# A change to a kernel

A Trainium2 kernel in Tile. Each change is traced through the code before it is run; then its result is given, and at the end why.

## The inputs

From the reference program:

~~~python
D_MODEL = 1024
BATCH = 1
SEQ = 512
DEPTH = 2
CHUNK = 64
N_META = 16
N_HEADS_A = 8
HEAD_DIM = 64
D_A = N_HEADS_A * HEAD_DIM
N_IDX_HEADS = 8
IDX_DIM = HEAD_DIM
TOPK_MAX = 256
POOL_WINDOWS = (2, 4, 8, 16)
N_POOL_GROUPS = len(POOL_WINDOWS)
D_B = D_MODEL // 2
POOL_GROUP_DIM = D_B // N_POOL_GROUPS
Q_BLOCK = 128
ROPE_THETA = 10000.0
EPS = 1e-6
NEG_INF = -1e30
IN_WIDTHS = (D_A, HEAD_DIM, HEAD_DIM, D_A, D_B, D_B, N_IDX_HEADS * IDX_DIM, IDX_DIM, N_IDX_HEADS, 2 * D_MODEL)
D_IN = sum(IN_WIDTHS)
kernel_name = 'hybrid_dsa_pool_gated_block'
_drawn_inputs = setup_inputs
def setup_inputs(seed: int = 0) -> dict:
    key = jax.random.key(seed)
    ks = jax.random.split(key, 12)
    def nrm(k, shape, scale):
        return scale * jax.random.normal(k, shape, jnp.float32)
    return {
        'x': nrm(ks[0], (BATCH, SEQ, D_MODEL), 1.0),
        'meta_tokens': nrm(ks[1], (N_META, D_MODEL), 1.0),
        'norm_gain': 1.0 + nrm(ks[2], (DEPTH, D_MODEL), 0.05),
        'w_in': nrm(ks[3], (DEPTH, D_MODEL, D_IN), D_MODEL ** -0.5),
        'q_norm_gain': 1.0 + nrm(ks[4], (DEPTH, HEAD_DIM), 0.05),
        'k_norm_gain': 1.0 + nrm(ks[5], (DEPTH, HEAD_DIM), 0.05),
        'pool_w': nrm(ks[6], (DEPTH, N_POOL_GROUPS, POOL_GROUP_DIM, POOL_GROUP_DIM), POOL_GROUP_DIM ** -0.5),
        'pool_b': nrm(ks[7], (DEPTH, D_B), 0.02),
        'pool_scale': 1.0 + nrm(ks[8], (DEPTH, D_B), 0.1),
        'w_branch_a': nrm(ks[9], (DEPTH, D_A, D_MODEL), D_A ** -0.5),
        'w_branch_b': nrm(ks[10], (DEPTH, D_B, D_MODEL), D_B ** -0.5),
        'w_out': nrm(ks[11], (DEPTH, D_MODEL, D_MODEL), D_MODEL ** -0.5),
    }
def setup_inputs(seed=0):
    import zlib
    import numpy as np
    out = dict(_drawn_inputs(seed))
    spreads = {}
    factors = {'q_norm_gain': 8.0, 'k_norm_gain': 8.0, 'pool_b': 6.016}
    for name, (base, spread) in spreads.items():
        noise = np.random.default_rng([zlib.crc32(name.encode()), seed]).standard_normal(out[name].shape)
        drawn = base * np.exp(spread * noise) if base else spread * noise
        out[name] = jnp.asarray(drawn.astype(out[name].dtype))
    for name, factor in factors.items():
        out[name] = (out[name] * factor).astype(out[name].dtype)
    return out
~~~

## The kernel

This version passes the check below. Parts that the changes do not touch are left out, as marked.

~~~python
from collections import deque
from contextlib import ExitStack, nullcontext
import concourse.bass as bass
import concourse.tile as tile
from concourse import mybir
from concourse._compat import with_exitstack
F32 = mybir.dt.float32
F32R = mybir.dt.float32r
AF = mybir.ActivationFunctionType
OP = mybir.AluOpType
AX = mybir.AxisListType
D = 1024
KT = D // 128
T = 528
NM = 16
NH = 8
HD = 64
EPS = 1e-6
BIG = 1e30
TAKEN = -3e38
IDX_SCALE = (NH ** -0.5) * (HD ** -0.5)
TOK = [(0, 16), (16, 128), (144, 128), (272, 128), (400, 128)]
HB = 272
NCOL = 968
LB = 6
PB = 4
R_ATT = (1.95, 1.7)
FULL = 1.0
# ... lines 29 to 35 stand in the diff
QN = 2
R_IDX = 3
UF = 2
QI = 3
LEAD = 5
NK = [144, 272, 400, 528]
KPARTS = [[(0, 144)], [(0, 272)], [(0, 400)], [(0, 272), (272, 256)]]
KV = 200
class Metered:
    def __init__(self, engine, cost):
        self.engine, self.cost, self.us = engine, cost, 0.0
    def __getattr__(self, name):
# ... lines 48 to 70 left out
def tile_block(ctx: ExitStack, tc: tile.TileContext, x, meta, w_in, pool_w, w_a, w_b, w_out, rows, hgain, c_tab, out):
    nc = tc.nc
    act, gp = nc.scalar, nc.gpsimd
    pe, dve = Metered(nc.tensor, pe_cost), Metered(nc.vector, dve_cost)
    one = ctx.enter_context(tc.tile_pool(name="one", bufs=1))
    wpool = ctx.enter_context(tc.tile_pool(name="wpool", bufs=2))
    tmp = ctx.enter_context(tc.tile_pool(name="tmp", bufs=2))
# ... lines 78 to 82 left out
    def bank(tag, dt=F32):
        return psum.tile([128, 512], dt, tag=tag, name=tag, bufs=BANKS[tag])
# ... lines 85 to 89 left out
    for l in range(2):
        wi = w_rows(w_in[l], 0, w_in.shape[2])
        keep |= {len(chunks), len(chunks) + 2}
        chunks.append([(wi[:, :, 2176:2432], 0)])
        plain.add(len(chunks))
        chunks.append([(wi[:, :, 512:640], 0), (wi[:, :, 2688:2816], 128)])
        mb = [3784, 4040, 4296, 4552]
        order = [2432, 1664, 1920, 1408, 1152, 0, 640, 896, 256]
        chunks += [[(wi[:, :, c:c + 256], 0)] for c in order]
# ... lines 99 to 104 left out
    W = {"load": 0, "prep": 0, "use": 0}
    raws, ready = {}, {}
    def w_place():
        c = W["load"]
        W["load"] += 1
        kt = chunks[c][0][0].shape[1]
        raws[c] = [wpool.tile([128, kt // 2, 2048 // kt], F32, tag="raw", name="raw", bufs=4) for s in range(2)]
        return c
    def w_fetch(c, s):
        kt = chunks[c][0][0].shape[1]
        for src, o in chunks[c]:
            nc.sync.dma_start(raws[c][s][:, :, o:o + src.shape[2]], src[:, s * kt // 2:(s + 1) * kt // 2, :])
    def w_load():
        if W["load"] < len(chunks):
            c = w_place()
            for s in range(2):
                w_fetch(c, s)
# ... lines 122 to 130 left out
    def w_prep_enqueue(casts_first=False, after=None):
        c = W["prep"]
        if c >= len(chunks):
            return
        W["prep"] += 1
# ... lines 136 to 149 left out
        def high(s):
            his[s] = split(0)
            act.copy(his[s], raws[c][s])
        def low(s):
            dve.tensor_sub(split(1), raws[c][s], f(his[s]))
            if s == 1 and c not in keep:
                del raws[c]
                w_load()
# ... lines 158 to 176 left out
        elif c in by_dma:
            prep_q.extend((lambda: minus(0), lambda: minus(1), lambda: plus(0)))
            if c in metas:
                prep_q.append(lambda: meta_queries(metas[c], raws[c]))
            prep_q.append(lambda: plus(1))
        else:
            prep_q.extend((lambda: high(0), second, lambda: low(1)))
    def mixed_prep(c):
        r0, r1 = raws[c]
        blk = {"a11": r0[:, :, 0:128], "a21": r0[:, :, 128:256], "a12": r1[:, :, 0:128], "a22": r1[:, :, 128:256]}
        src = {"a11": "a11", "a12": "a12", "a22": "a22", "s3": "a11", "s2": "s2", "s1": "a21", "s4": "a12"}
        ops = ready[c]
        def hi(n):
            t = w_tile().rearrange("p (s k e) -> p s k e", s=2, k=4)
            ops[n] = t
            act.copy(t[:, 0], blk[src[n]])
        def lo(n):
            dve.tensor_sub(ops[n][:, 1], blk[src[n]], f(ops[n][:, 0]))
# ... lines 195 to 202 left out
        def i2():
# ... lines 204 to 207 left out
            mix(dve, "a21", "a21", "a22", OP.add)
# ... lines 209 to 223 left out
        def i8():
            lo("a22")
            del raws[c]
            w_load()
# ... lines 228 to 237 left out
    def chunk(ahead=True):
        flush_prep()
        c = W["use"]
        W["use"] += 1
        if ahead:
            w_prep_enqueue()
        return ready.pop(c)
# ... lines 245 to 248 left out
    def later(fn, n=2):
        pend.append((count[0] + n, fn))
# ... lines 251 to 266 left out
    def group_done():
        count[0] += 1
        due = [p for p in pend if p[0] <= count[0]]
        for p in due:
            pend.remove(p)
        for p in due:
            p[1]()
        if prep_q and hold[0]:
            hold[0] -= 1
            prep_one()
        half_done()
        spare[0] += FULL * (pe.us - seen[0]) - (dve.us - seen[1])
        spare[0] = min(spare[0], CAP)
        seen[0], seen[1] = pe.us, dve.us
        while spare[0] > 0 and sel:
            before = dve.us
            try:
                next(sel[0])
            except StopIteration:
                sel.popleft()
            spare[0] -= dve.us - before
        seen[1] = dve.us
    def flush():
        while pend:
            pend.popleft()[1]()
    def drain():
        while fill:
            pump()
    consts = one.tile([128, NCOL], F32, name="consts")
    par = one.tile([32, 128], F32, name="par")
    start = one.tile([128, 2, D], F32, tag="D", name="start")
    junk, mt = start[:, 0, :], start[:16, 1, :]
    dma = nc.sync.dma_start
# ... lines 300 to 308 stand in the diff
                      c_tab[64:, 328:].rearrange("p (s t d) -> p s t d", s=2, t=5)[:, :, 1, :])
# ... lines 310 to 317 stand in the diff
    dve.tensor_copy(idle[:, :256], f(idle[:, :256]))
    def spin(n):
        ps = bank("d")
# ... lines 321 to 339 stand in the diff
    hmask = consts[:, 320:328]
    ctab = consts[:, 328:648].rearrange("p (t d) -> p t d", t=5)
    stab = consts[:, 648:968].rearrange("p (t d) -> p t d", t=5)
# ... lines 343 to 349 stand in the diff
    dram = ctx.enter_context(tc.tile_pool(name="dram", bufs=1, space=bass.MemoryType.DRAM))
    KK = one.tile([128, 2, T], F32R, name="KK")
    KI = {}
    V = one.tile([128, 4, 64], F32, name="V")
    VM = one.tile([16, 64], F32, name="VM")
    wab = one.tile([128, 3, NH], F32, name="wab")
    wsg = one.tile([128, 3, NH], F32, name="wsg")
    Cg = one.tile([128, 5, 64], F32, name="Cg")
    Sg = one.tile([128, 5, 64], F32, name="Sg")
    BV = one.tile([128, 4, 2, 64], F32, name="BV")
    RQ = one.tile([128, 4, NH], F32, name="RQ")
    qm = one.tile([128, NH, 16], F32R, name="qm")
    NR = one.tile([128, 4, NH], F32, name="NR")
    def small(n, name):
        return tmp.tile([128, n], F32, tag=f"sm{n}", name=name, bufs=6)
    def sheet(n, name):
        if n > HB:
            return tmp.tile([128, 544], F32, tag="L", name=name, bufs=LB)
        return tmp.tile([128, HB], F32, tag="tt", name=name, bufs=6)
    def tables(l, keys):
        if keys:
            gk = tmp.tile([128, 64], F32, tag="gk", name="gk", bufs=1)
            gp.tensor_scalar(gk, gains[:, 1, l], -0.125, None, op0=OP.mult)
        g = gk if keys else gains[:, 0, l]
        def bc(g):
            return g[:, None, :].to_broadcast([128, 5, 64])
        def sw(g):
            return g.rearrange("p (a d) -> p a d", a=2)[:, None, ::-1, :].to_broadcast([128, 5, 2, 32])
        s4 = stab.rearrange("p t (a d) -> p t a d", a=2)
        gp.tensor_tensor(Cg, ctab, bc(g), op=OP.mult)
        gp.tensor_tensor(Sg.rearrange("p t (a d) -> p t a d", a=2), s4, sw(g), op=OP.mult)
    def inv_rms(o, i, eng=gp):
        half = mhalf[:o.shape[0], :1].to_broadcast(list(o.shape))
        if i is not None:
            eng.tensor_scalar(o, i, EPS, None, op0=OP.add)
        return gp.tensor_tensor(o, o, half, op=OP.pow).ins
    hhi = one.tile([128, KT, T], F32R, name="hhi")
    hlo = one.tile([128, KT, T], F32R, name="hlo")
    H = hhi, hlo
    NF = [None]
    NM = []
    def norm_cols(l, rstd, tiles):
        a, b = TOK[tiles[0]][0], sum(TOK[tiles[-1]])
        rb = bank("a")
        for t in tiles:
            s, m = TOK[t]
            pe.transpose(rb[:, s - a:s - a + m], rstd[:m, t:t + 1].to_broadcast([m, 128]), ident[:m, :m])
        if a == 0:
            NF[0] = [one.tile([128, 4, T], F32, tag=tag, name="nf") for tag in ("Ahi", "Alo")]
        def column(k):
            dve.scalar_tensor_tensor(NF[0][k // 4][:, k % 4, a:b], RES[0][:, k, a:b],
                                     parT[:, l * 8 + k:l * 8 + k + 1], rb[:, :b - a], op0=OP.mult, op1=OP.mult)
        return column
    def norm_half(l, hf, rstd, lag=1, pool=(1, 3, 5, 7), done=False):
        a, n = (0, HB) if hf == 0 else (HB, T - HB)
        column = (lambda k: None) if done else norm_cols(l, rstd, (0, 1, 2) if hf == 0 else (3, 4))
        nf = [NF[0][k // 4][:, k % 4, a:a + n] for k in range(KT)]
        for k in range(KT + lag):
            if k < KT:
                column(k)
                end = act.copy(hhi[:, k, a:a + n], nf[k])
            if k >= lag:
                j = k - lag
                (gp if j in pool else dve).tensor_sub(hlo[:, j, a:a + n], nf[j], f(hhi[:, j, a:a + n]))
        return end.ins
    def by_columns(ps, n, passes):
        for p, (h, w) in enumerate(passes):
            for k in range(KT):
                j = slice(32 * (k % 4), 32 * (k % 4) + 32)
                pe.matmul(ps[j, :n], h(k), w(k), start=p == 0 and k < 4, stop=p == len(passes) - 1 and k >= 4,
                          skip_group_check=True)
    def meta_sum(ps, n, then):
        part = tmp.tile([128, HB], F32, tag="tt", name="part", bufs=6)
        act.copy(part[:, :n], ps[:, :n])
        def add():
            total = bank("a")
            pe.matmul(total[:16, :n], fold[:, :16], part[:, :n], start=True, stop=True)
            then(total)
        later(add, 1)
    def meta_queries(g, raw):
        ps = bank("d")
        by_columns(ps, 256, [(lambda k: NM[k // 4][:, k % 4, :], lambda k: raw[k // 4][:, k % 4, :])])
        dst = qm[:, 4 * g:4 * g + 4, :]
        later(lambda: meta_sum(ps, 256, lambda total: q_post(0, total, True, dst, g)), 1)
    def tok_group(t, w):
        e = 256
        s, m = TOK[t]
        ps = bank("d")
        for h in H:
            for k in range(KT):
                pe.matmul(ps[:m, :e], h[:, k, s:s + m], w[0][k][:, :e], start=k == 0 and h is hhi, stop=False)
                if h is hlo and k == 3:
                    half_done()
        for k in range(KT):
            pe.matmul(ps[:m, :e], hhi[:, k, s:s + m], w[1][k][:, :e], start=False, stop=k == KT - 1)
        return ps
    def plain_mm(ps, t, k, raw):
        s, m = TOK[t]
        pe.matmul(ps[:m, :KV], NF[0][k // 4][:, k % 4, s:s + m], raw[k // 4][:, k % 4, :KV], start=k == 0,
# ... lines 449 to 456 stand in the diff
        return pss
    def plain_group(t, raw):
        ps = bank("d")
        for k in range(KT):
            plain_mm(ps, t, k, raw)
            if k == 3:
                half_done()
        return ps
    def dense(w, mt_, a, n, rhs=H, kt=KT, late=False):
        ps = bank("d")
        c = slice(mt_ * 128, (mt_ + 1) * 128)
        steps = [(w[0], r, k) for k in range(kt) for r in rhs] + [(w[1], rhs[0], k) for k in range(kt)]
        if late:
            steps.sort(key=lambda e: e[2] == kt - 1 if late == "k" else e[1] is rhs[1])
        parts = max(n * kt // 1024, 1)
        for e, (ww, r, k) in enumerate(steps):
            pe.matmul(ps[:, :n], ww[k][:, c], r[:, k, a:a + n], start=e == 0, stop=e == len(steps) - 1)
            if (e + 1) % (len(steps) // parts) == 0 and e + 1 < len(steps):
                (group_done if (e + 1) * 4 // len(steps) == 2 and parts == 4 else half_done)()
        return ps
    def swapped(ap, h):
        return ap.rearrange("p (h a d) -> p h a d", h=h, a=2)[:, :, ::-1, :]
    def kv_post(l, t, ps):
        s, m = TOK[t]
        p2 = ps[:m, :256].rearrange("p (g c) -> p g c", g=2)[:, :, 0:64]
# ... lines 482 to 490 stand in the diff
        for g, (C, S) in enumerate(((Cg, Sg), (ctab, stab))):
            dve.tensor_tensor(v1[:, g], p2[:, g], C[:m, t], op=OP.mult)
            dve.tensor_tensor(t2[:m, 64 * g:64 * g + 64].rearrange("p (a d) -> p a d", a=2),
# ... lines 494 to 508 stand in the diff
                for h in range(NH):
                    dve.tensor_scalar(BV[:, h // 2, h % 2, :], rp[:, :64], hmask[:, h:h + 1], None, op0=OP.mult)
            later(meta_values, 3)
        gp.tensor_tensor(t1[:m, :128], t1[:m, :128], t2[:m, :128], op=OP.add)
        ks = tmp.tile([128, 4, 128], F32R, tag="P", name="ks", bufs=PB)
# ... lines 514 to 520 stand in the diff
        def trans():
            tp = bank("a", F32R)
            for j in range(4):
                pe.transpose(tp[:, j * 128:j * 128 + m], ks[:m, j, :], identr[:m, :m])
            t4 = f(tp).rearrange("p (g j c) -> p g j c", g=2, j=2)
            act.copy(KK[:, :, s:s + m], t4[:, 0, :, :m])
            act.copy(KI[0][:, :, s:s + m], t4[:, 1, :, :m])
        later(second, 1)
        later(third, 2)
        later(trans, 4)
    def q_post(t, ps, normed, dst, g=0):
        s, m = TOK[t]
        p3 = ps[:m, :256].rearrange("p (h d) -> p h d", h=4)
        t1 = tmp.tile([128, HB], F32, tag="tt", name="t1", bufs=6)
        t2 = tmp.tile([128, HB], F32, tag="tt", name="t2", bufs=6)
        v1 = t1[:m, :256].rearrange("p (h d) -> p h d", h=4)
        C, S = (Cg[:m, t], Sg[:m, t]) if normed else (ctab[:m, t], stab[:m, t])
        dve.tensor_tensor(v1, p3, C[:, None, :].to_broadcast([m, 4, 64]), op=OP.mult)
        dve.tensor_tensor(t2[:m, :256].rearrange("p (h a d) -> p h a d", h=4, a=2), swapped(ps[:m, :256], 4),
                          S.rearrange("p (a d) -> p a d", a=2)[:, None, :, :].to_broadcast([m, 4, 2, 32]), op=OP.mult)
        if normed:
            sq = tmp.tile([128, HB], F32, tag="tt", name="sq", bufs=6)
            act.activation(sq[:m, :256], ps[:m, :256], AF.Square, scale=HD ** -0.5)
            ss = small(4, "ss4")
            rq = small(4, "rq")
        def norms():
            dve.tensor_reduce(ss[:m], sq[:m, :256].rearrange("p (h d) -> p h d", h=4), axis=AX.X, op=OP.add)
            inv_rms(rq[:m] if t == 0 else RQ[:, t - 1, 4 * g:4 * g + 4], ss[:m], dve)
        if normed and t == 0:
            norms()
        gp.tensor_tensor(t1[:m, :256], t1[:m, :256], t2[:m, :256], op=OP.add)
# ... lines 552 to 555 left out
        def second():
            if normed and t == 0:
                dve.tensor_tensor(v1, v1, rq[:m, :, None].to_broadcast([m, 4, 64]), op=OP.mult)
            act.copy(qs[:m, :, 0:64], v1)
            if normed and t:
                norms()
        def third():
            dve.tensor_sub(qs[:m, :, 64:128], v1, f(qs[:m, :, 0:64]))
        def trans():
            tp = bank("a", F32R)
            for h in range(4):
                pe.transpose(tp[:, h * 128:h * 128 + m], qs[:m, h, :], identr[:m, :m])
            act.copy(dst, f(tp).rearrange("p (h c) -> p h c", h=4)[:, :, :m])
        later(second, 1)
        later(third, QN if normed else QI)
        later(trans, QN + 1 if normed else QI + 1)
    SC = {}
    def index_steps(i, g, qS):
        n = NK[i]
        for hh in range(4):
            h = 4 * g + hh
            r = tmp.tile([128, 544], F32, tag="L", name="r", bufs=LB)
            for o, w in KPARTS[i]:
                ps = bank("a")
# ... lines 580 to 582 left out
                act.activation(r[:, o:o + e], ps[:, :e], AF.Relu, scale=wab[:, i - 1, h:h + 1])
            later(lambda h=h, r=r: accumulate(i, h, r), 1)
            yield
    def accumulate(i, h, r):
        n = NK[i]
        if h == 0:
            SC[i] = tmp.tile([128, n], F32, tag=f"sc{i}", name=f"sc{i}", bufs=1)
            dve.tensor_scalar(SC[i], r[:, :n], wsg[:, i - 1, 0:1], 0.0, op0=OP.mult, op1=OP.add)
        else:
            dve.scalar_tensor_tensor(SC[i], r[:, :n], wsg[:, i - 1, h:h + 1], SC[i], op0=OP.mult, op1=OP.add)
        if h == NH - 1:
            dve.memset(SC[i][0:64, n - 64:n], -BIG)
            if i % 2:
                sel.append(topk_steps([i - 1, i]))
    X0 = {name: one.tile([128, n], F32, name=f"late_{name}") for name, n in (("w", NH), ("abs", 4), ("sign", 4))}
    def late_weights():
        wp = bank("a")
        w4 = X0["w"].rearrange("p (g a b) -> p a g b", g=2, a=2)
        for a in range(2):
            pe.matmul(wp[64 * a:64 * a + 64, :4].rearrange("p (g b) -> p g b", g=2), ident[:, 64:128], w4[:, a],
                      start=True, stop=True)
        act.activation(X0["abs"], wp[:, :4], AF.Abs, scale=IDX_SCALE)
        act.activation(X0["sign"], wp[:, :4], AF.Sign, scale=-1.0)
    def late_queries(g, raw, now):
        ps = bank("d")
        for k in range(KT):
            for a in range(2):
                pe.matmul(ps[64 * a:64 * a + 64, :128], NF[0][k // 4][:, k % 4, 80:144],
                          raw[k // 4][:, k % 4, 128 * a:128 * a + 128], start=k == 0, stop=k == KT - 1,
                          skip_group_check=True)
        def post():
            p3 = ps[:, :128].rearrange("p (h d) -> p h d", h=2)
            t1 = tmp.tile([128, HB], F32, tag="tt", name="t1", bufs=6)
            t2 = tmp.tile([128, HB], F32, tag="tt", name="t2", bufs=6)
            v1 = t1[:, :128].rearrange("p (h d) -> p h d", h=2)
            dve.tensor_tensor(v1, p3, ctab0[:, None, :].to_broadcast([128, 2, 64]), op=OP.mult)
            dve.tensor_tensor(t2[:, :128].rearrange("p (h a d) -> p h a d", h=2, a=2), swapped(ps[:, :128], 2),
                              stab0.rearrange("p (a d) -> p a d", a=2)[:, None, :, :].to_broadcast([128, 2, 2, 32]),
                              op=OP.mult)
            gp.tensor_tensor(t1[:, :128], t1[:, :128], t2[:, :128], op=OP.add)
            qs = tmp.tile([128, 2, 128], F32R, tag="P", name="qs", bufs=PB)
            dst = tmp.tile([128, 2, 128], F32R, tag="B", name="q0", bufs=8)
            def trans():
                tp = bank("a", F32R)
                for b in range(2):
                    pe.transpose(tp[:, b * 128:b * 128 + 128], qs[:, b, :], identr)
                act.copy(dst, f(tp)[:, :256].rearrange("p (h c) -> p h c", h=2))
            later(lambda: act.copy(qs[:, :, 0:64], v1), 1)
            later(lambda: dve.tensor_sub(qs[:, :, 64:128], v1, f(qs[:, :, 0:64])), QI)
            later(trans, QI + 1)
            later(lambda: fill.append(late_scores(g, dst)), FI - 1)
        if now:
            post()
        else:
            later(post, 1)
    def late_scores(g, q):
        n = NK[0]
        for b in range(2):
            r = tmp.tile([128, 544], F32, tag="L", name="r", bufs=LB)
            ps = bank("a")
# ... lines 643 to 645 left out
            act.activation(r[:, n - 1::-1], ps[:, :n], AF.Relu, scale=X0["abs"][:, e:e + 1])
# ... lines 647 to 659 left out
        ps = bank("a")
# ... lines 661 to 684 left out
    def attention(ensure):
# ... lines 686 to 690 left out
                pms[i] = tmp.tile([128, NH, 16], F32, tag="pm", name="pm")
# ... lines 692 to 701 left out
        def soft(u):
# ... lines 703 to 706 left out
            for hh, pi, o, w, ps in st[u]:
# ... lines 708 to 710 left out
                dve.tensor_tensor_reduce(L[hh][:, o:o + e], ps[:, :e], SC[i][:, n - 1::-1] if i == 0 else SC[i][:, o:o + e], 1.0,
                                         3e38 if pi == 0 else mn[:, hh:hh + 1], op0=OP.add, op1=OP.min,
                                         accum_out=mn[:, hh:hh + 1])
            dve.tensor_tensor(mn, mn, RQ[:, i, 2 * j:2 * j + 2], op=OP.mult)
            for hh in range(2):
                h = 2 * j + hh
                act.activation(L[hh][:, :n], L[hh][:, :n], AF.Exp, scale=NR[:, i, h:h + 1], bias=mn[:, hh:hh + 1],
                               accum_out=sm[:, hh:hh + 1])
            st[u] = L, sm
        def scale(u):
# ... lines 721 to 729 left out
        def turn(u):
# ... lines 731 to 733 left out
            for b0 in range(1, i + 2, 2):
                bs = [b for b in (b0, b0 + 1) if b <= i + 1]
                tp = bank("a")
# ... lines 737 to 753 left out
        def meta_turn(i):
            tp = bank("a")
# ... lines 756 to 791 left out
    def meta_attn(qm):
        ps = bank("a")
# ... lines 794 to 806 left out
        tp = bank("a")
# ... lines 808 to 819 left out
    def sums_of_h(l, s0, n2):
        ts_ = one.tile([128, 2, 2, 4, T // 2], F32R, tag="R", name="hsum")
        c0, c1 = slice(s0, s0 + n2), slice(s0 + n2, s0 + 2 * n2)
        far = dram.tile([128, 2, 2, 2, n2], F32, name=f"far{l}")
        nf = NF[0]
        t1_ = []
        def sums(g):
            k = slice(2 * g, 2 * g + 2)
# ... lines 828 to 831 left out
            dma(far[:, 0, g], a0)
            act.copy(ts_[:, 1, 0, k, :n2], a1)
            act.copy(ts_[:, 0, 0, k, :n2], b1)
        def lows(g):
            k = slice(2 * g, 2 * g + 2)
            a1, b0, b1 = nf[0][:, k, c1], nf[1][:, k, c0], nf[1][:, k, c1]
            dve.tensor_tensor(b0, b0, b1, op=OP.subtract)
            dma(far[:, 1, g], b0)
            dve.tensor_sub(ts_[:, 1, 1, k, :n2], a1, f(ts_[:, 1, 0, k, :n2]))
            dve.tensor_sub(ts_[:, 0, 1, k, :n2], b1, f(ts_[:, 0, 0, k, :n2]))
        back = {}
        def fetch(w, g):
            if (w, g) == (0, 1):
                back[w, g] = [(slice(k, k + 1), sheet(n2, "hsheet")[:, None, :n2]) for k in (2, 3)]
            else:
                t = tmp.tile([128, T], F32, tag="B", name="hsheet", bufs=8) if w == 0 else sheet(T, "hsheet")
                back[w, g] = [(slice(2 * g, 2 * g + 2), t[:, :2 * n2].rearrange("p (k c) -> p k c", k=2))]
            for k, t in back[w, g]:
                dma(t, far[:, w, g, k.start - 2 * g:k.stop - 2 * g])
        def high(w, g):
            if w == 0 and not t1_:
                t1_.append(one.tile([128, 2, 4, T // 2], F32R, tag="Alo", name="hsum1"))
            for k, t in back[w, g]:
                act.copy(H[0][:, k, c1] if w else t1_[0][:, 0, k, :n2], t)
# ... lines 856 to 867 left out
        operands = {
# ... lines 869 to 872 left out
            "s2": lambda s, k: ts_[:, 0, s, k, :n2],
            "s3": lambda s, k: ts_[:, 1, s, k, :n2],
# ... lines 875 to 877 left out
    ROLES = [(0, 1, 2), (2, 0, 1), (1, 2, 0)]
    NEEDS = {"a11": 1, "a12": 2, "s2": 4, "s1": 5, "s3": 6, "s4": 7, "a22": 8}
    def mix_gates(zb, ta, s0, n2, operands, splits, alos):
        base = popped[0] - progress[W["use"]]
        for q in range(8):
            c = W["use"]
            W["use"] += 1
            ops = ready[c]
            w_prep_enqueue()
            bs = [bank("d") for _ in range(3)]
            U, S, X = (bs[r] for r in ROLES[q % 3])
# ... lines 889 to 897 left out
            def end():
                done[0] += 1
                group_done()
                while prep_q and (popped[0] < base + 9 * q + LEAD + done[0] * 9 // 7 or (q == 7 and done[0] > 4)):
                    prep_one()
            def gate(eh, t, src, in_sheet):
                j = 2 * q + eh
                cs = slice(s0 + t * n2, s0 + (t + 1) * n2)
                if q < 4:
                    th = src if in_sheet else sheet(n2, "th")[:, :n2]
                    act.activation(th, src, AF.Tanh, scale=0.5)
                    d = zb[:, j, cs]
                    later(lambda: dve.scalar_tensor_tensor(d, th, 1.0, d, op0=OP.add, op1=OP.mult), 2)
                else:
                    act.activation(ta[j - KT][:, cs], src, AF.Tanh, scale=0.5)
            def total(eh, t, ps, part):
                o = sheet(n2, "c")[:, :n2]
                dve.tensor_tensor(o, ps[:, :n2], part, op=OP.add)
                gate(eh, t, o, True)
            def out(ps, name):
                o = sheet(n2, name)[:, :n2]
                act.copy(o, ps[:, :n2])
                return o
            if q >= 4:
                for j in (2 * q - KT, 2 * q + 1 - KT):
                    ta[j] = tmp.tile([128, T], F32, tag="B", name="ta", bufs=8)
# ... lines 924 to 926 left out
            product(X, "a12", True)
# ... lines 928 to 930 left out
            total(0, 0, X, p1)
            end()
            product(S, "s1", True)
            p5 = out(S, "p5")
            end()
            if q == 7:
                alos()
            product(U, "s3", False)
            total(1, 1, U, p5)
            end()
            product(S, "s4", False)
            end()
            product(U, "a22", False)
            total(0, 1, S, u)
            gate(1, 0, U[:, :n2], False)
# ... lines 946 to 1002 stand in the diff
    for l in range(2):
        full = [(0, 0, HB, 0), (1, HB, T - HB, 0)]
        halves = full if l == 0 else [(1, 16, T - 16, 0)]
        KI[0] = one.tile([128, 2, T], F32R, tag="C", name="KI")
        kept = dram.tile([128, KT, T], F32, name="kept0") if l == 0 else rows_kept
        def turn_rows(k):
            t = room[0][:, k % 4]
            dve.transpose(t, RES[0][:, k, 16:])
            rows_ = rows_kept.rearrange("(b i) f -> i b f", i=32)
            def leave():
                for a in range(4):
                    dma(rows_[:, :, k * 128 + 32 * a:k * 128 + 32 * a + 32],
                        t[32 * a:32 * a + 32].rearrange("p (b j) -> p b j", j=32))
            later(leave, 1)
        rate[0] = R_IDX
        def index_queries(t, g, w):
            qi = tmp.tile([128, 4, 128], F32R, tag="B", name="qi", bufs=8)
            ps = tok_group(t, w)
# ... lines 1021 to 1034 stand in the diff
        group_done()
        turns = deque(range(4, KT))
# ... lines 1037 to 1046 stand in the diff
            else:
                index_queries(t, 0, w)
            if l and t > 2:
                turn_rows(turns.popleft())
            group_done()
            if (what, t) == ("k", 4):
                del raws[kv]
                w_load()
                w_prep_enqueue(True, halved)
        w = chunk()
        for t in range(1, 5):
            if t == 1:
                late_chunk(1, early_raw + 2)
            else:
                index_queries(t, 1, w)
            for k in (2 * t - 2, 2 * t - 1) if l == 0 else ():
                dma(kept[:, k, :], RES[0][:, k, :])
            group_done()
        s0, n2 = (0, T // 2) if l == 0 else (16, (T - 16) // 2)
        early, late, last_sum, operands = sums_of_h(l, s0, n2)
        def queries(g):
            w = chunk()
            for t in range(1, 5):
                dst = QS[t - 1, g] = tmp.tile([128, 4, 128], F32R, tag="B", name="qq", bufs=8)
                ps = tok_group(t, w)
                later(lambda t=t, ps=ps, dst=dst: q_post(t, ps, True, dst, g), 1)
                group_done()
        tables(l, False)
        sb = one.tile([128, 4, T], F32, tag="D", name="silb")
        for c in range(2):
            w = chunk()
            for mi in range(2):
                j = 2 * c + mi
                for hf, a, n, o in halves:
                    ps = dense(w, mi, a, n)
                    th = sheet(n, "th")
                    act.activation(th[:, :n], ps[:, :n], AF.Tanh, scale=0.5)
                    later(lambda th=th, ps=ps, j=j, a=a, n=n: dve.scalar_tensor_tensor(
                        sb[:, j, a:a + n], th[:, :n], 1.0, ps[:, :n], op0=OP.add, op1=OP.mult), 1)
                    group_done()
                    if hf and early:
# ... lines 1088 to 1090 left out
        mhi = one.tile([128, 4, T], F32R, tag="Ahi", name="mhi")
        mlo = one.tile([128, 4, T], F32R, tag="Alo", name="mlo")
        def finish(j, u, cur):
            dve.scalar_tensor_tensor(cur[:, 16:544], cur[:, 16:544], 1.0 / (2 << j), u[:, 16:544], op0=OP.mult,
                                     op1=OP.subtract)
        def mix(j, u, pj, l=l, pw=pw, sb=sb, mhi=mhi, mlo=mlo, halves=halves):
            b = parT[:, 16 + 4 * l + j:17 + 4 * l + j]
            s = psc[:, 4 * l + j:4 * l + j + 1]
            pss = []
            for hf, a, n, o in halves:
                ps = bank("a")
                pe.matmul(ps[:, :n], pw[:, j, :], pj[:, 16 + a:16 + a + n], start=True, stop=True)
                pss.append(ps)
            def second():
                for (hf, a, n, o), ps in zip(halves, pss):
                    d = sb[:, j, a:a + n]
                    dve.scalar_tensor_tensor(d, ps[:, :n], b, d, op0=OP.add, op1=OP.mult)
                    act.activation(mhi[:, j, a:a + n], d, AF.Copy, scale=s)
            def third():
                for hf, a, n, o in halves:
                    dve.scalar_tensor_tensor(mlo[:, j, a:a + n], sb[:, j, a:a + n], s, f(mhi[:, j, a:a + n]),
                                             op0=OP.mult, op1=OP.subtract)
            later(second, 1)
            later(third, 2)
        drain()
        for c in (1, 0):
            w = chunk()
            for mi in (1, 0):
                j = 2 * c + mi
                u = tmp.tile([128, 544], F32, tag="L", name="u", bufs=LB)
                gp.memset(u[:, 0:16], 0.0)
                for hf, a, n, o in full:
                    ps = dense(w, mi, a, n)
                    act.copy(u[:, 16 + a:16 + a + n], ps[:, :n])
                    group_done()
                cur, other = u, None
                for e in range(j + 1):
# ... lines 1128 to 1130 left out
                    gp.tensor_tensor(nxt[:, lo_:544], cur[:, lo_:544], cur[:, lo_ - d:544 - d], op=OP.add)
                    other = cur if cur is not u else None
                    cur = nxt
                gp.tensor_tensor(cur[:, 16:32], cur[:, 16:32], rect[:, j, :], op=OP.mult)
                later(lambda j=j, u=u, cur=cur: finish(j, u, cur), UF + j // 2)
                later(lambda j=j, u=u, cur=cur: mix(j, u, cur), UF + 1 + j // 2)
        zb = one.tile([128, KT, T], F32, tag="C", name="zb")
        ta = {}
        queries(0)
        sa = one.tile([128, 4, T], F32, tag="D", name="sila")
        SIL["a"] = sa
        for c in range(2):
            w = chunk()
            for mi in range(2):
                j = 2 * c + mi
                for hf, a, n, o in halves:
                    ps = dense(w, mi, a, n)
                    th = sheet(n, "th")
                    act.activation(th[:, :n], ps[:, :n], AF.Tanh, scale=0.5)
                    later(lambda th=th, ps=ps, j=j, a=a, n=n: dve.scalar_tensor_tensor(
                        sa[:, j, a:a + n], th[:, :n], 1.0, ps[:, :n], op0=OP.add, op1=OP.mult), 1)
                    group_done()
# ... lines 1153 to 1163 left out
        fill.append(attend())
# ... lines 1165 to 1168 left out
        for c in range(2):
            w = chunk()
# ... lines 1171 to 1199 left out
        for c in range(2):
            w = chunk()
            for mi in range(4):
# ... lines 1203 to 1215 left out
                if c == 0:
                    if mi == 0:
                        RES[0] = one.tile([128, KT, T] if l == 0 else [128, 4, D], F32, tag="R", name="res")
# ... lines 1219 to 1223 left out
        if l == 0:
# ... lines 1225 to 1256 left out
            room[0] = one.tile([128, 4, 512], F32, tag="D", name="turned")
# ... lines 1258 to 1274 left out
            hooks = {0: lambda: stats(1), 1: lambda: norm_half(1, 1, mm, KT)}
# ... lines 1276 to 1293 left out
_OUT = (1, 512, 1024)
# ... lines 1295 to 1317 left out
def kernel(**inputs):
# ... lines 1319 to 1324 left out
    rows = [np.asarray(inputs[n]).reshape(-1, 128) for n in ('norm_gain', 'pool_b', 'pool_scale')]
    heads = [np.asarray(inputs[n]).reshape(-1) for n in ('q_norm_gain', 'k_norm_gain')]
    given += [("rows", np.concatenate(rows)), ("head_gains", np.concatenate(heads)), ("tables", _tables())]
    for name, a in given:
        arrays[f"in_{name}_dram"] = a
        args.append(nc.dram_tensor(f"in_{name}_dram", a.shape, mybir.dt.from_np(a.dtype), kind="ExternalInput").ap())
    args.append(nc.dram_tensor("out_0_dram", _OUT, F32, kind="ExternalOutput").ap())
# ... lines 1332 to 1335 left out
~~~

## The check

Each version is built for the chip and then run in the instruction-level simulator with its race detector on. The run must end, and the outputs must be finite and agree with the reference within bounds. A version can fail by a data race, a semaphore race, a deadlock, NaN or inf, wrong values, a read of memory that it has not written, or a refusal by the build. The simulator fills memory that was never written with NaN and refuses most reads of bytes that still belong to an earlier tile. Tile gives a tile its slot at its first write; tiles of one tag take their slots in the order in which the code first writes them, while other ready work may be reordered; a deadlock over slots is found when the kernel is built.

## Change 1, to the kernel above

~~~diff
--- before.py
+++ after.py
@@ -29,7 +29,6 @@
 CAP = 1.5
 W0 = 16
 W1 = 4
-W2 = 3
 LAG0 = 2
 LAG2 = 3
 FI = 6
@@ -300,9 +299,8 @@
     xt = one.tile([128, 4, D], F32, tag="C", name="xt")
     dma(consts[:, :128], c_tab[:, :128])
     dma(xt[:, 0, :], x[0, 0:128, :])
-    dma(xt[:, 1, :], x[0, 128:256, :])
+    act.dma_start(par, rows)
     act.dma_start(mt, meta)
-    act.dma_start(par, rows)
     late_tab = one.tile([128, 2, 64], F32, name="late_tab")
     for a in range(2):
         act.dma_start(late_tab[64 * a:64 * a + 64],
@@ -310,8 +308,6 @@
     warm = one.tile([128, 1], F32, name="warm")
     ones = one.tile([128, 1], F32, name="ones")
     dve.memset(ones, 1.0)
-    mhalf = one.tile([128, 1], F32, name="mhalf")
-    dve.memset(mhalf, -0.5)
     act.activation(warm, ones, AF.Exp)
     idle = tmp.tile([128, 544], F32R, tag="L", name="idle", bufs=LB)
     dve.memset(f(idle[:, :256]), 0.0)
@@ -321,19 +317,16 @@
         for _ in range(n):
             pe.matmul(ps[:, :256], idle[:, :128], idle[:, :256], start=True, stop=True)
     spin(W0)
-    roused = one.tile([128, 1], F32, name="roused")
-    gp.tensor_scalar(roused, ones, EPS, None, op0=OP.add)
-    gp.tensor_tensor(roused, roused, mhalf, op=OP.pow)
     gains = one.tile([128, 2, 2, 64], F32, name="gains")
     first, kv = w_place(), w_place()
-    w_fetch(kv, 0)
-    w_fetch(kv, 1)
+    for s in range(2):
+        w_fetch(kv, s)
+    for t in range(1, 4):
+        dma(xt[:, t, :], x[0, t * 128:(t + 1) * 128, :])
     dma(consts[:, 128:], c_tab[:, 128:])
     dma(gains, bass.AP(tensor=hgain.tensor, offset=hgain.offset, ap=[[0, 128], [128, 2], [64, 2], [1, 64]]))
     for s in range(2):
         w_fetch(first, s)
-    for t in range(2, 4):
-        dma(xt[:, t, :], x[0, t * 128:(t + 1) * 128, :])
     ident = consts[:, 0:128]
     rect = consts[:, 128:192].rearrange("p (g c) -> p g c", g=4)
     repl = consts[:16, 192:320]
@@ -343,7 +336,11 @@
     ctab0, stab0 = late_tab[:, 0], late_tab[:, 1]
     identr = one.tile([128, 128], F32R, name="identr")
     act.copy(identr, ident)
+    mhalf = one.tile([128, 1], F32, name="mhalf")
+    dve.memset(mhalf, -0.5)
     parT = one.tile([128, 32], F32, name="parT")
+    rowed = one.tile([128, 6, 5], F32, name="rowed")
+    rk0, rstd, ss0, e0, hr, ir = (rowed[:, i] for i in range(6))
     fold = one.tile([128, 32], F32, name="fold")
     psc = one.tile([128, 8], F32, name="psc")
     RES = [one.tile([128, KT, T], F32, tag="R", name="res")]
@@ -449,8 +446,8 @@
                   stop=k == KT - 1)
     def plain_trio(raw, mid):
         pss = [bank("v"), bank("d"), bank("d")]
-        for t in (1, 2):
-            for k in range(KT):
+        for k in range(KT):
+            for t in (1, 2):
                 plain_mm(pss[t], t, k, raw)
         mid()
         by_columns(pss[0], KV, [(lambda k: NF[0][k // 4][:, k % 4, 0:32], lambda k: raw[k // 4][:, k % 4, :KV])])
@@ -482,9 +479,14 @@
         sq = tmp.tile([128, 64], F32, tag="tt", name="sq", bufs=6)
         ss = small(1, "ss")
         act.activation(sq[:m], ps[:m, 0:64], AF.Square, scale=HD ** -0.5, accum_out=ss[:m])
-        rk = small(1, "rk")
-        with tc.issue_after(first_root[0]) if l == 0 else nullcontext():
+        if l == 0:
+            act.activation(ss[:m], ss[:m], AF.Relu, bias=e0[:m, t:t + 1])
+            gp.tensor_tensor(rk0[:m, t:t + 1], ss[:m], mhalf[:m], op=OP.pow)
+            half, raised, plain_ = hr[:m, t:t + 1], ir[:m, t:t + 1], rstd[:m, t:t + 1]
+        else:
+            rk = small(1, "rk")
             inv_rms(rk[:m], ss[:m])
+            half, raised, plain_ = 0.5, IDX_SCALE, 1.0
         t1 = tmp.tile([128, HB], F32, tag="tt", name="t1", bufs=6)
         t2 = tmp.tile([128, HB], F32, tag="tt", name="t2", bufs=6)
         v1 = t1[:m, :128].rearrange("p (g d) -> p g d", g=2)
@@ -494,15 +496,15 @@
                               p2[:, g].rearrange("p (a d) -> p a d", a=2)[:, ::-1, :],
                               S[:m, t].rearrange("p (a d) -> p a d", a=2), op=OP.mult)
         if t:
-            act.activation(V[:, t - 1, :], ps[:, 64:128], AF.Copy, scale=0.5)
+            act.activation(V[:, t - 1, :], ps[:, 64:128], AF.Copy, scale=half)
             if t == 1:
-                act.copy(X0["w"], ps[:, 192:200])
-                later(late_weights, 3)
+                act.activation(X0["w"], ps[:, 192:200], AF.Copy, scale=plain_)
+                later(late_weights, 1)
             else:
-                act.activation(wab[:, t - 2], ps[:, 192:200], AF.Abs, scale=IDX_SCALE)
+                act.activation(wab[:, t - 2], ps[:, 192:200], AF.Abs, scale=raised)
                 act.activation(wsg[:, t - 2], ps[:, 192:200], AF.Sign)
         else:
-            act.activation(VM, ps[:m, 64:128], AF.Copy, scale=0.5)
+            act.activation(VM, ps[:m, 64:128], AF.Copy, scale=half)
             def meta_values():
                 rp = bank("a")
                 pe.matmul(rp[:, :64], repl, VM, start=True, stop=True)
@@ -514,7 +516,10 @@
         k4 = ks[:m].rearrange("p (g a) (b d) -> p g a b d", g=2, b=2)
         b1 = v1[:, :, None, :].to_broadcast([m, 2, 2, 64])
         def second():
-            dve.tensor_scalar(t1[:m, :64], t1[:m, :64], rk[:m], None, op0=OP.mult)
+            if l == 0:
+                dve.tensor_tensor(v1, v1, rowed[:m, 0:2, t:t + 1].to_broadcast([m, 2, 64]), op=OP.mult)
+            else:
+                dve.tensor_scalar(t1[:m, :64], t1[:m, :64], rk[:m], None, op0=OP.mult)
             act.copy(k4[:, :, 0], b1)
         def third():
             dve.tensor_sub(k4[:, :, 1], b1, f(k4[:, :, 0]))
@@ -946,57 +951,80 @@
             end()
             splits()
             ready.pop(c)
-    ss0 = one.tile([128, 5], F32, name="ss0")
-    rstd = one.tile([128, 5], F32, name="rstd0")
     dve.memset(ss0, 1.0)
-    first_root = [None]
-    def x_half(hf, after=None):
-        a, n = (0, HB) if hf == 0 else (HB, T - HB)
-        ts_ = (0, 1, 2) if hf == 0 else (3, 4)
-        raised = None
-        for t in ts_:
-            s, m = TOK[t]
-            src = mt if t == 0 else xt[:, t - 1, :]
-            if t == 2:
-                dve.tensor_tensor_reduce(RES[0].rearrange("p k t -> p (k t)")[:, :D], src, src, 1.0 / D, 0.0,
-                                         op0=OP.mult, op1=OP.add, accum_out=ss0[:m, t:t + 1])
-            else:
-                with tc.issue_after(after) if after else nullcontext():
-                    squared = act.activation(junk[:m], src, AF.Square, scale=D ** -0.5, accum_out=ss0[:m, t:t + 1]).ins
-        for c in (slice(0, 2), slice(2, 3)) if hf == 0 else (slice(3, 5),):
-            with tc.issue_after(raised) if raised else nullcontext():
-                raised = inv_rms(rstd[:, c], ss0[:, c])
-        first_root[0] = raised
-        for t in (1, 0, 2) if hf == 0 else ts_:
-            s, m = TOK[t]
-            src = mt if t == 0 else xt[:, t - 1, :]
-            kk = KT if t == 0 else 4
-            for k0 in range(0, KT, kk):
-                tp = bank("v" if t == 0 else "a")
-                for k in range(kk):
-                    c = (k0 + k) * 128
-                    pe.transpose(tp[:, k * m:(k + 1) * m], src[:, c:c + 128], ident[:m, :m])
-                with tc.issue_after(squared):
-                    (act.copy if (t, k0) in ((1, 4), (2, 0), (2, 4), (3, 4), (4, 4)) else dve.tensor_copy)(
-                        RES[0][:, k0:k0 + kk, s:s + m], tp[:, :kk * m].rearrange("p (k c) -> p k c", k=kk))
-    x_half(0)
-    tp = bank("d")
-    pe.transpose(tp[:, :32], par, ident[:32, :32])
-    dve.tensor_copy(parT, tp[:, :32])
-    spin(W1)
-    first_tile = norm_cols(0, rstd, (0, 1))
-    spin(W2)
-    second_tile = norm_cols(0, rstd, (2,))
-    for column in (first_tile, second_tile):
+    def x_rows(t):
+        return mt if t == 0 else xt[:, t - 1, :]
+    def x_turn(t):
+        s, m = TOK[t]
+        kk = KT if t == 0 else 4
+        for k0 in range(0, KT, kk):
+            tp = bank("v" if t == 0 else "a")
+            for k in range(kk):
+                c = (k0 + k) * 128
+                pe.transpose(tp[:, k * m:(k + 1) * m], x_rows(t)[:, c:c + 128], ident[:m, :m])
+            (act.copy if k0 else dve.tensor_copy)(
+                RES[0][:, k0:k0 + kk, s:s + m], tp[:, :kk * m].rearrange("p (k c) -> p k c", k=kk))
+    def x_roots(tiles):
+        for t in tiles:
+            m = TOK[t][1]
+            act.activation(junk[:m], x_rows(t), AF.Square, scale=D ** -0.5, accum_out=ss0[:m, t:t + 1])
+        c = slice(tiles[0], tiles[-1] + 1)
+        inv_rms(rstd[:, c], ss0[:, c])
+        gp.tensor_scalar(e0[:, c], ss0[:, c], EPS, EPS * EPS, op0=OP.mult, op1=OP.add)
+    def row_scales(tiles):
+        c = slice(tiles[0], tiles[-1] + 1)
+        dve.tensor_scalar(hr[:, c], rstd[:, c], 0.5, None, op0=OP.mult)
+        dve.tensor_scalar(ir[:, c], rstd[:, c], IDX_SCALE, None, op0=OP.mult)
+    def gained(s):
+        w = raws[kv][s][:, :, :KV]
+        dve.tensor_tensor(w, w, parT[:, 4 * s:4 * s + 4, None].to_broadcast([128, 4, KV]), op=OP.mult)
+    def x_mm(ps, t, ks):
+        s, m = TOK[t]
+        for k in ks:
+            pe.matmul(ps[:m, :KV], RES[0][:, k, s:s + m], raws[kv][k // 4][:, k % 4, :KV], start=k == 0,
+                      stop=k == KT - 1)
+    def first_keys():
+        tp = bank("d")
+        pe.transpose(tp[:, :32], par, ident[:32, :32])
+        dve.tensor_copy(parT, tp[:, :32])
+        x_roots((0, 1))
+        x_turn(1)
+        gained(0)
+        x_turn(0)
+        spin(W1)
+        pss = [None, bank("d"), bank("d")]
+        x_mm(pss[1], 1, range(4))
+        gained(1)
+        column = norm_cols(0, rstd, (0, 1))
         for k in range(KT):
             column(k)
-    halved = norm_half(0, 0, rstd, KT, (), True)
-    for b in range(2):
-        NM.append(tmp.tile([128, 4, 32], F32, tag="pm", name="nm"))
-        act.copy(NM[b], NF[0][b][:, :, 0:32])
-    dve.tensor_scalar(psc, parT[:, 24:32], 0.5, None, op0=OP.mult)
-    dve.tensor_reduce(fold, ident.rearrange("p (j c) -> p c j", j=4), axis=AX.X, op=OP.add)
-    tables(0, True)
+        x_mm(pss[1], 1, range(4, KT))
+        x_roots((2,))
+        x_turn(2)
+        dve.tensor_scalar(psc, parT[:, 24:32], 0.5, None, op0=OP.mult)
+        dve.tensor_reduce(fold, ident.rearrange("p (j c) -> p c j", j=4), axis=AX.X, op=OP.add)
+        pss[0] = bank("v")
+        by_columns(pss[0], KV, [(lambda k: RES[0][:, k, 0:32], lambda k: raws[kv][k // 4][:, k % 4, :KV])])
+        column = norm_cols(0, rstd, (2,))
+        for k in range(4):
+            column(k)
+        x_turn(3)
+        for k in range(4, KT):
+            column(k)
+        x_roots((3, 4))
+        tables(0, True)
+        x_mm(pss[2], 2, range(KT))
+        row_scales((0, 1, 2))
+        halved = norm_half(0, 0, None, KT, (1, 3, 5, 7), True)
+        for b in range(2):
+            NM.append(tmp.tile([128, 4, 32], F32, tag="pm", name="nm"))
+            act.copy(NM[b], NF[0][b][:, :, 0:32])
+        x_turn(4)
+        return pss, halved
+    def x_group(t):
+        ps = bank("d")
+        x_mm(ps, t, range(KT))
+        later(lambda: kv_post(0, t, ps), 1)
     hooks = {0: lambda: None}
     rows_kept = dram.tile([T - 16, D], F32, name="kept1")
     room = [None]
@@ -1021,14 +1049,13 @@
             later(lambda: q_post(t, ps, False, qi), 1)
             later(lambda: fill.append(index_steps(t - 1, g, qi)), FI)
         kv = W["use"] + 1
-        pss = plain_trio(raws[kv], hooks[0])
+        early_raw = W["use"]
         if l == 0:
-            w_prep_enqueue(True)
-        early_raw = W["use"]
-        w = chunk()
-        W["use"] += 1
-        if l == 0:
-            x_half(1, halved)
+            pss, halved = first_keys()
+        else:
+            pss = plain_trio(raws[kv], hooks[0])
+            w = chunk()
+            W["use"] += 1
         for t in (1, 2):
             later(lambda t=t, ps=pss[t]: kv_post(l, t, ps), 1)
         later(lambda ps=pss[0]: meta_sum(ps, KV, lambda total: kv_post(l, 0, total)), 1)
@@ -1037,10 +1064,33 @@
         def late_chunk(g, c, now=False):
             late_queries(g, raws.pop(c), now)
             w_load()
-        late_chunk(0, early_raw, True)
-        halved = norm_half(0, 1, rstd, KT) if l == 0 else hooks[1]()
-        group_done()
-        for what, t in (("q", 2), ("k", 3), ("k", 4), ("q", 3), ("q", 4)):
+        if l == 0:
+            x_group(3)
+            group_done()
+            w_prep_enqueue(True)
+            w = chunk()
+            W["use"] += 1
+            column = norm_cols(0, rstd, (3, 4))
+            row_scales((3, 4))
+            x_group(4)
+            group_done()
+            for k in range(KT):
+                column(k)
+            late_chunk(0, early_raw, True)
+            del raws[kv]
+            w_load()
+            halved = norm_half(0, 1, None, KT, (1, 3, 5, 7), True)
+            group_done()
+            index_queries(2, 0, w)
+            group_done()
+            w_prep_enqueue(True, halved)
+            order = ("q", 3), ("q", 4)
+        else:
+            late_chunk(0, early_raw, True)
+            halved = hooks[1]()
+            group_done()
+            order = ("q", 2), ("k", 3), ("k", 4), ("q", 3), ("q", 4)
+        for what, t in order:
             if what == "k":
                 ps = plain_group(t, raws[kv])
                 later(lambda t=t, ps=ps: kv_post(l, t, ps), 1)
~~~

### Trace

1. The hunks in order.
- `W2` is removed.
- DMA order: `par` moves ahead of `mt` on the act queue; `xt[:, 1:4]` loads follow `w_fetch(kv, s)` on sync.
- `mhalf` is made later; `roused` goes.
- New tile `rowed` [128, 6, 5] F32, sliced into `rk0, rstd, ss0, e0, hr, ir`.
- `plain_trio`: k becomes the outer loop over two `d` banks.
- `kv_post`: for l == 0, new root through `e0`, and scales `half = hr`, `raised = ir`, `plain_ = rstd`; `late_weights` delay goes from 3 to 1.
- `second`: l == 0 multiplies both groups by `rowed[:m, 0:2, t:t+1]`.
- `x_half` is replaced by `x_turn`, `x_roots`, `row_scales`, `gained`, `x_mm`, `first_keys`, `x_group`.
- Layer start: l == 0 runs `first_keys`, then tiles 3 and 4 by `x_group`.

2. `W2`: its only printed use was `spin(W2)`, which is removed too. `roused` and `first_root` also lose their printed uses together. `mhalf` is now written before `first_keys` calls `inv_rms`, so its first reader comes after its writer.

3. Algebra of the keys. Raw projection r = (x·gain)W, true key k = rstd·r. The required factor on r is rstd·(rstd²·ms(r) + EPS)^-0.5 = (ms(r) + EPS/rstd²)^-0.5, and EPS/rstd² = EPS·(ss0 + EPS). The code has `e0 = ss0*EPS + EPS*EPS`, then a Relu with `bias=e0`, then pow. They agree, and Relu leaves a positive sum unchanged. The index half needs rstd; `rowed[:, 0:2]` is (`rk0`, `rstd`), matching g = 0, 1. Values are right here.

4. Is `gained` applied to the right rows? Half s holds k-tiles 4s..4s+3, and it multiplies by `parT[:, 4*s:4*s+4]`, the layer 0 gain at index l*8+k. `parT` is written just before from `par`. `x_mm(pss[1], 1, range(4))` reads only half 0 and follows `gained(0)`; half 1 is read after `gained(1)`. Sound.

5. `by_columns(pss[0], ...)` reads `RES[0][:, k, 0:32]`. Columns 0..15 come from `x_turn(0)` and 16..143 from `x_turn(1)`, both earlier. It uses all 8 k; the weights are gained. Output rows 16..31 of each group come from real tokens, harmless. Closed by those two calls.

6. Two accumulation groups now interleave in `plain_trio`: `pss[1]` and `pss[2]` are separate `bank("d")` tiles. The Trainium skill's PSUM page confines the clear of written bits to the bank addressed, so a start in one bank does not disturb the other.

7. PSUM order for layer 0. First writes of tag `d`: parT's `tp`, `spin`'s `ps`, `pss[1]`, `pss[2]`; then `x_group`. Of tag `v`: two transposes of tile 0, then `pss[0]`. Each earlier holder is read out by a printed copy before the next need. `BANKS` is left out, but `pss[1]` and `pss[2]` plus one were already held together in `plain_trio`'s flow.

8. Does `xt` (tag `C`) outlive the first write of `KI[0]`, same tag, one slot? The last reads of `xt` are `x_turn(4)` and `x_roots((3, 4))`, inside `first_keys`. `KI[0]` is first written in `trans`, `later(trans, 4)` from a `kv_post` that starts after `first_keys`. No cycle.

9. `NF[0]` is created in `norm_cols(0, rstd, (0, 1))` with a = 0. Calls with (2,) and (3, 4) have a = 144 and 272 and reuse it. Columns 0..271 are written before `norm_half(0, 0, ..., True)`; 272..527 before `norm_half(0, 1, ..., True)`. `late_queries` reads 80..143, available.

10. Writers of `rowed` against readers. `rstd`, `ss0`, `e0`: `x_roots((0,1))`, `((2,))`, `((3,4))` cover columns 0..4, all in `first_keys`; `ss0` is also preset by memset. `rk0` column t is written in the same `kv_post`. `hr` and `ir`: `row_scales((0, 1, 2))` inside `first_keys` writes columns 0..2. Columns 3 and 4 are written only by `row_scales((3, 4))`. Is that before tile 3's reader?

11. Run the queue by hand. Let the count be c. After `first_keys`, `kv_post` for tiles 1 and 2 and `meta_sum` are queued at c+1. The unchanged `group_done()` after this hunk makes the count c+1 and runs them; `kv_post` 1 and 2 read `hr[:, 1:2]`, `hr[:, 2:3]` and `ir[:, 2:3]`, all written. `meta_sum` queues its `add` for c+2, which later reads `hr[:16, 0:1]`, written.

12. Next, `x_group(3)` ends in `later(lambda: kv_post(0, t, ps), 1)`, entry (c+2, fn). The very next line is `group_done()`: `count[0] += 1` gives c+2, `due = [p for p in pend if p[0] <= count[0]]` contains it, and `p[1]()` runs `kv_post(0, 3, ps)` at that point. In its body, immediately and not in a deferred function: `act.activation(V[:, t - 1, :], ps[:, 64:128], AF.Copy, scale=half)` with `half = hr[:128, 3:4]`, then `act.activation(wab[:, t - 2], ..., AF.Abs, scale=raised)` with `raised = ir[:128, 3:4]`.

13. `row_scales((3, 4))` stands after that: `w_prep_enqueue(True)`, `chunk()`, `norm_cols(0, rstd, (3, 4))`, then `row_scales((3, 4))`. Program order is therefore read of `hr[:, 3]`, then write of it. Tile derives dependencies from that order, so the later write waits for the read, not the reverse. No reordering can rescue it. The other writes to `rowed` touch other bytes: there is no memset of the whole tile, only `ss0`. The tile has its own name in the one-buffer pool, and no earlier write of these columns is printed.

14. Tile 4: `x_group(4)` follows `row_scales((3, 4))`, so `hr[:, 4]` and `ir[:, 4]` are written before `kv_post(0, 4)`. Only tile 3 is affected.

15. Operand legality: [P,1] scales on ScalarE reads are per-partition pointers, which the Trainium skill's ScalarE page allows; gpsimd's pow touches only SBUF (`ss`, `mhalf`, `rk0`). `late_weights` at delay 1 runs one group after its input `X0["w"]` is written. No build fault is seen there.

16. Weighing: the formulas, gains and slot orders hold, but tile 3 uses `hr[:, 3:4]` and `ir[:, 3:4]` before their only writer, on every schedule. The bytes were never written and hold the simulator's NaN fill; left to flow on, this would put NaN in `V[:, 2, :]` and in the scores. The first thing met is the read of unwritten memory itself, with NaN as its nearest alternative label. The forecast is a failure by that read.

Verdict before the run: it reads memory that it has not written, or goes out of bounds (chance of passing: 4 in 100).

### Result

The version read memory that it had not written, or went out of bounds.

~~~text
RuntimeError: Attempt to read data for sbuf tensor rowed_125 (id: 22) accessed memory that's uninitialized
~~~

## Trying a fix

Steps 12 and 13 of the trace found this: `rowed_125` is the tile `rowed`, and `kv_post(0, 3, ps)` reads `hr[:, 3:4]` and `ir[:, 3:4]` before `row_scales((3, 4))`, their only writer. That call has to precede the `group_done()` after `x_group(3)`.

~~~diff
--- before.py
+++ after.py
@@ -1067,4 +1067,5 @@
         if l == 0:
             x_group(3)
+            row_scales((3, 4))
             group_done()
             w_prep_enqueue(True)
@@ -1072,5 +1073,4 @@
             W["use"] += 1
             column = norm_cols(0, rstd, (3, 4))
-            row_scales((3, 4))
             x_group(4)
             group_done()
~~~

Both columns of `hr` and `ir` are now written before any `kv_post` that reads them, and their source `rstd[:, 3:5]` is complete after `x_roots((3, 4))` in `first_keys`. Only two small VectorE instructions move, so no tile, bank or queue count changes. The remaining risk is a later fault of the large reordering, such as a race or a value error, that the early stop hid. Chance of passing: 87 in 100.

The patched version passed the check.

The pass confirms that tile 3's scales are now written before `kv_post(0, 3, ps)` reads them, and that no second fault shows in this check; the patched version was not run on a chip. The patch cures the fault. It gives up only the later place of `row_scales((3, 4))`: VectorE now meets it before tile 3's `kv_post`. A call just before `x_group(3)`, or a wider `row_scales` in `first_keys`, would also come early enough by the printed order.

## Why change 1 failed

Dependencies follow the order in which the code issues accesses, so a read issued before its writer is not held for it, and here the simulator refuses the read of bytes never written.

Before the change `kv_post` took the constants 0.5 and `IDX_SCALE` as these scales, so no scale tile had to be ready.

A chip would be harmed: ScalarE would scale `V[:, 2, :]` and `wab[:, 1]` by leftover bytes, and the later write could not mend them.

The trace in hindsight. The forecast before the run was right. Steps 10 to 13 decided it: the queue count c+2 and the single writer of `hr` and `ir` columns 3 and 4 recount correctly.

Step 7 is false: "two transposes of tile 0" in tag `v`; for t = 0, `kk = KT`, so the loop runs once and takes one bank, holding eight transposes. Its list of tag `d` also starts at "parT's `tp`", but `spin(W0)` writes a `d` bank before it. "Each earlier holder is read out by a printed copy" fails for both spin banks, which no printed copy reads.

Step 7's bank budget rested on the left-out `BANKS`; that the patched version passed settles that its build found room and no slot deadlock. That pass also clears, for this check, the key algebra of step 3 and the `xt` reuse of step 8.

To carry over. When a change feeds a deferred callback from a newly computed tile, run the queue counts by hand to find the call that runs the callback. Check that the bytes it reads have a writer issued before that read, either before that call or earlier within it.
